# A change to a kernel

A Trainium2 kernel in Tile. Each change is traced through the code before it is run; then its result is given, and at the end why.

## The inputs

From the reference program:

~~~python
D_MODEL = 1024
BATCH = 1
SEQ = 512
DEPTH = 2
CHUNK = 64
N_EVEN = (DEPTH + 1) // 2
N_ODD = DEPTH // 2
EPS = 1e-6
POOL_WINDOWS = (2, 4, 8, 16)
POOL_GROUP = D_MODEL // 8
POOL_WIDTH = POOL_GROUP * len(POOL_WINDOWS)
SC_WIDTH = D_MODEL // 2
SC_GROUPS = 8
CONV_WIDTH = 3
AB_IN = POOL_WIDTH + 3 * SC_WIDTH
AB_OUT = POOL_WIDTH + SC_WIDTH
GLA_HEADS = 4
GLA_DK = D_MODEL // 2
GLA_DV = D_MODEL
GLA_HK = GLA_DK // GLA_HEADS
GLA_HV = GLA_DV // GLA_HEADS
GLA_RANK = 16
GLA_TAU = 16.0
GLA_IN = 2 * GLA_DK + 2 * GLA_DV + GLA_RANK
D_FF = 2816
kernel_name = "hybrid_pool_shortconv_gla_convffn"
_drawn_inputs = setup_inputs
def setup_inputs(seed: int = 0) -> dict:
    key = jax.random.key(seed)
    ks = jax.random.split(key, 24)
    nrm = jax.random.normal
    f = jnp.float32
    return {
        "x": nrm(ks[0], (BATCH, SEQ, D_MODEL), f),
        "mix_norm": 1.0 + 0.02 * nrm(ks[1], (DEPTH, D_MODEL), f),
        "ffn_norm": 1.0 + 0.02 * nrm(ks[2], (DEPTH, D_MODEL), f),
        "ab_w_in": nrm(ks[3], (N_EVEN, D_MODEL, AB_IN), f) * D_MODEL ** -0.5,
        "pool_w": nrm(ks[4], (N_EVEN, len(POOL_WINDOWS), POOL_GROUP, POOL_GROUP), f) * POOL_GROUP ** -0.5,
        "pool_b": 0.02 * nrm(ks[5], (N_EVEN, POOL_WIDTH), f),
        "pool_scale": 1.0 + 0.02 * nrm(ks[6], (N_EVEN, POOL_WIDTH), f),
        "sc_conv_w": nrm(ks[7], (N_EVEN, CONV_WIDTH, SC_WIDTH), f) * CONV_WIDTH ** -0.5,
        "sc_conv_b": 0.02 * nrm(ks[8], (N_EVEN, SC_WIDTH), f),
        "ab_w_out": nrm(ks[9], (N_EVEN, AB_OUT, D_MODEL), f) * AB_OUT ** -0.5,
        "gla_w_in": nrm(ks[10], (N_ODD, D_MODEL, GLA_IN), f) * D_MODEL ** -0.5,
        "gla_w_g2": nrm(ks[11], (N_ODD, GLA_RANK, GLA_DK), f) * GLA_RANK ** -0.5,
        "gla_b_g": 0.1 * nrm(ks[12], (N_ODD, GLA_DK), f),
        "gla_norm": 1.0 + 0.02 * nrm(ks[13], (N_ODD, GLA_HV), f),
        "gla_w_out": nrm(ks[14], (N_ODD, GLA_DV, D_MODEL), f) * GLA_DV ** -0.5,
        "ffn_w_up": nrm(ks[15], (DEPTH, D_MODEL, 2 * D_FF), f) * D_MODEL ** -0.5,
        "ffn_conv_w": nrm(ks[16], (DEPTH, CONV_WIDTH, D_FF), f) * CONV_WIDTH ** -0.5,
        "ffn_conv_b": 0.02 * nrm(ks[17], (DEPTH, D_FF), f),
        "ffn_w_down": nrm(ks[18], (DEPTH, D_FF, D_MODEL), f) * D_FF ** -0.5,
        "final_norm": 1.0 + 0.02 * nrm(ks[19], (D_MODEL,), f),
    }
def setup_inputs(seed=0):
    import zlib
    import numpy as np
    out = dict(_drawn_inputs(seed))
    spreads = {}
    factors = {'ffn_norm': 2.883,
     'pool_b': 3.753,
     'pool_scale': 4.369,
     'sc_conv_b': 4.108,
     'gla_b_g': 3.266,
     'gla_norm': 6.956,
     'ffn_conv_b': 4.32,
     'final_norm': 2.848}
    for name, (base, spread) in spreads.items():
        noise = np.random.default_rng([zlib.crc32(name.encode()), seed]).standard_normal(out[name].shape)
        drawn = base * np.exp(spread * noise) if base else spread * noise
        out[name] = __import__('jax').numpy.asarray(drawn.astype(out[name].dtype))
    for name, factor in factors.items():
        out[name] = (out[name] * factor).astype(out[name].dtype)
    return out
~~~

## The kernel

This version passes the check below. Parts that the changes do not touch are left out, as marked.

~~~python
from contextlib import ExitStack
import concourse.bass as bass
import concourse.tile as tile
from concourse import mybir
from concourse._compat import with_exitstack
F32 = mybir.dt.float32
F32R = mybir.dt.float32r
I32 = mybir.dt.int32
RSQRT_BITS = float(0x5F3759DF)
AF = mybir.ActivationFunctionType
ALU = mybir.AluOpType
P = 128
T = 512
D = 1024
KD = D // P
DFF = 2816
NF = DFF // P
WINDOWS = (2, 4, 8, 16)
CHUNK = 64
NCH = T // CHUNK
NTT = T // P
HEADS = 4
EPS = 1e-6
VG = 1040
RANK = 16
STACK = 96
VG_COLS = (272, 256, 256, 256)
VG_K = ((3, 3, 2), (4, 4), (4, 4), (4, 4))
WBLK = 1024
# ... lines 30 to 36 stand in the diff
HK = KD // 2
QUARTER = HK * P
TILE_ORDER = (0, 4, 1, 5, 2, 6, 3, 7)
UNIT = 1.364
MM = 0.2272
PAIR = 7 * UNIT
PLAIN = 8 * UNIT
NORM = 0.46
PE_AT = {"p1": 0, "p2": 1, "p6": 3, "p5": 5, "p7": 6, "p4": 9, "p3": 11}
LEFT = {
    "p1": ("a1", 0), "p2": ("a1", 1), "p6": ("s2", 0), "p5": ("s31p", 1), "p7": ("s31p", 0), "p4": ("a2", 1),
    "p3": ("a2", 0),
}
# ... lines 50 to 64 stand in the diff
    ("mix0", 8), ("mix1", 8), ("ffn0", 8), ("ffn1", 8), ("fin", 8),
    ("pool_b", 4), ("pool_scale", 4), ("sc_w", 12), ("sc_b", 4),
    ("b_g", 4), ("gnorm", 2),
    ("fw0", 66), ("fw1", 66), ("fb0", 22), ("fb1", 22),
):
    COLS[_name] = _n
    _n += _w
NCOLS = _n
@with_exitstack
def trunk_kernel(ctx, tc, xT, cols, w_first, w_lead, w_ab, w_pool, w_abo, w_vg, w_qk, w_r, w_g2, w_go, w_up, w_dn, w_ds, w_de, out):
    nc = tc.nc
    V, S, G, PE = nc.vector, nc.scalar, nc.gpsimd, nc.tensor
    cp = ctx.enter_context(tc.tile_pool(name="cp", bufs=1))
    big = ctx.enter_context(tc.tile_pool(name="big", bufs=NBIG))
    wp = ctx.enter_context(tc.tile_pool(name="wp", bufs=3))
    wsp = ctx.enter_context(tc.tile_pool(name="wsp", bufs=4))
    hp = ctx.enter_context(tc.tile_pool(name="hp", bufs=2))
    sp = ctx.enter_context(tc.tile_pool(name="sp", bufs=2))
    ps = ctx.enter_context(tc.tile_pool(name="ps", bufs=8, space=bass.MemoryType.PSUM))
    def slot(dt=F32, name="s"):
        return big.tile([P, T], dt, tag="s", name=name)
    stage = {}
    def open_stage(name, bufs=NSIDE):
# ... lines 88 to 90 left out
        stage[name] = stage["stack"].enter_context(tc.tile_pool(name=name, bufs=bufs))
    def side(dt=F32, name="s"):
        return stage["side"].tile([P, T], dt, tag="s", name=name)
    open_stage("side")
    def half(name):
        return hp.tile([P, H], F32, tag="h", name=name)
    def bank(name="ps"):
        return ps.tile([P, T], F32, tag="ps", name=name)
# ... lines 99 to 109 left out
    def lead_load(k0, k1):
        raw = wp.tile([P, WBLK], F32, tag="raw", name="raw_lead")[:, : (k1 - k0) * T]
        src = w_lead[k0 - 1 : k1 - 1].rearrange("k p n -> p k n")
        nc.sync.dma_start(raw.rearrange("p (k n) -> p k n", n=T), src)
        lead.append((raw, k0, k1))
    def x_load(k):
        nc.sync.dma_start(x[k], xT[k * P : (k + 1) * P, :])
    first = wp.tile([P, WBLK], F32, tag="raw", name="raw_lead")[:, : T + KD]
# ... lines 118 to 151 left out
    G.memset(ident, 1.0)
    G.affine_select(ident, ident, [[-1, P]], ALU.is_equal, 0.0, base=0, channel_multiplier=1)
    inv = cp.tile([P, 16], F32, tag="inv", name="inv")
    for t in range(16):
        G.memset(inv[:, t : t + 1], 1.0 / (t + 1))
    def f32(ap):
        return ap.bitcast(F32)
    def split(hi, lo, src):
        S.activation(hi, src, AF.Copy)
        V.tensor_tensor(lo, src, f32(hi), ALU.subtract)
    def down_blocks():
        yield from ((j, k0, kt) for k0, kt in zip(DOWN_AT, DOWN_K) for j in range(4))
        yield from ((j, k0, kt) for j in range(4, KD) for k0, kt in zip(DOWN_AT, DOWN_K))
    def weight_order():
# ... lines 166 to 170 left out
        for l in range(2):
            for j, k0, kt in down_blocks():
                yield w_dn[l, j, :, k0 * P : (k0 + kt) * P], kt, P, SKEW * (l == 1 and j == KD - 1)
            if l == 0:
                off = 0
                for n, ks in zip(VG_COLS, VG_K):
                    for kt in ks:
# ... lines 178 to 186 left out
    def fetch_steps():
        src, kt, n, *skew = next(order)
# ... lines 189 to 191 left out
        raw = wp.tile([P, WBLK], F32, tag="raw", name="raw")[:, :m]
        loads.append(nc.sync.dma_start(raw, src).ins)
        parts = []
        def high():
            parts.append(wsp.tile([P, WPITCH], F32R, tag="hi", name="hi")[:, h0 : h0 + m])
            S.activation(parts[0], raw, AF.Copy)
        def low():
            parts.append(wsp.tile([P, WPITCH], F32R, tag="lo", name="lo")[:, h0 : h0 + m])
            V.tensor_tensor(parts[1], raw, f32(parts[0]), ALU.subtract)
            ready.append([t.rearrange("p (k n) -> p k n", k=kt) for t in parts])
        return high, low
    def fetch():
        high, low = fetch_steps()
        high()
        low()
# ... lines 207 to 224 left out
    def accumulate(out, wh, wl, ah, al, first=True, last=True, step=None, cut=0, loose=False, each=None):
# ... lines 226 to 230 left out
        for i, (w, a) in enumerate(((wh, ah), (wh, al), (wl, ah))):
# ... lines 232 to 251 left out
    def square_acc(k, acc, ts=slice(0, T)):
# ... lines 253 to 258 left out
    def rsqrt_small(dst, ssum, n, width, between=None):
# ... lines 260 to 262 left out
        S.activation(y, ssum, AF.Abs_reciprocal_sqrt, bias=eps_t, scale=1.0 / width)
# ... lines 264 to 268 left out
        V.scalar_tensor_tensor(dst, t, 1.5, y, ALU.add, ALU.mult)
    def norm_wide(acc, width, name="rs"):
# ... lines 271 to 273 left out
        def totals():
            b.append(bank("ss"))
            PE.matmul(b[0], ones_r, ah, start=True, stop=False)
            PE.matmul(b[0], ones_r, al, start=False, stop=True)
        return rs, (
            lambda: S.activation(ah, acc, AF.Copy),
            lambda: V.tensor_tensor(al, acc, f32(ah), ALU.subtract),
# ... lines 281 to 283 left out
            lambda: V.scalar_tensor_tensor(t, b[0], width * EPS, t, ALU.add, ALU.mult),
# ... lines 285 to 287 left out
    def spread_small(y, n):
        b = bank("bc")[:, : n * P]
        for c in range(n):
            PE.matmul(
                b[:, c * P : (c + 1) * P], y[:, c : c + 1].broadcast_to([P, P]), ident, start=True, stop=True
            )
        return b
    def sums(acc, c0=0, n=NTT):
        b = bank("ss")
# ... lines 297 to 299 left out
    def norm_rows(acc, first, second):
        y4 = sp.tile([P, NTT], F32, tag="y4", name="y4")
        rs = slot(name="rs")
        after(first, lambda: rsqrt_small(y4, sums(acc)[:, :NTT], NTT, D))
        after(second, lambda: S.activation(rs, spread_small(y4, NTT), AF.Copy))
        return y4, rs
    def conv_steps(u, wname, bname, j, nj):
        acc = []
        def tap(i):
# ... lines 309 to 311 left out
            else:
                a = acc[0][:, i:]
                V.scalar_tensor_tensor(a, u[:, : T - i], col(wname, (2 - i) * nj + j), a, ALU.mult, ALU.add)
# ... lines 315 to 323 left out
    lo_t, hi_t = slice(0, H), slice(H, T)
    k1, k2 = range(HK), range(HK, KD)
    def mix_parts(i, gname, minus_gain):
        m = {}
        def scale():
            m["x"] = slot(name="xg")
            S.activation(m["x"], x[i], AF.Copy, scale=col(gname, i))
        def first_sum():
# ... lines 332 to 335 left out
            V.tensor_tensor(m["t"][0][:, lo_t], xg[:, lo_t], xg[:, hi_t], ALU.subtract)
        def sums():
            xg, x2 = m["x"], x[i + HK]
            first_sum()
            ta, tb = m["t"]
            gain, minus = col(gname, i + HK), minus_gain[:, i : i + 1]
            V.scalar_tensor_tensor(tb[:, lo_t], x2[:, hi_t], gain, ta[:, lo_t], ALU.mult, ALU.add)
            V.scalar_tensor_tensor(tb[:, hi_t], x2[:, lo_t], minus, tb[:, lo_t], ALU.mult, ALU.add)
            V.scalar_tensor_tensor(ta[:, hi_t], x2[:, hi_t], gain, xg[:, hi_t], ALU.mult, ALU.subtract)
        def high():
            m["h"] = {}
            for n in (1, 0):
                m["h"][n] = slot(F32R, "th")
                S.activation(m["h"][n], m["t"][n], AF.Copy)
        def low():
            parts = {}
            for n in (1, 0):
                lo = slot(F32R, "tl")
                V.tensor_tensor(lo, m["t"][n], f32(m["h"][n]), ALU.subtract)
                parts[n] = m["h"][n], lo
            return parts
        return scale, first_sum, sums, high, low
    def operands(mixed):
        def of_x(ks, ts):
            return [xh[k][:, ts] for k in ks], [xl[k][:, ts] for k in ks]
        def of_mix(n, ts):
            return [mixed[i][n][0][:, ts] for i in k1], [mixed[i][n][1][:, ts] for i in k1]
        return {
            "p1": lambda: of_x(k1, lo_t), "p2": lambda: of_x(k2, lo_t), "p3": lambda: of_x(k2, hi_t),
            "p5": lambda: of_mix(0, lo_t), "p7": lambda: of_mix(0, hi_t),
            "p6": lambda: of_mix(1, lo_t), "p4": lambda: of_mix(1, hi_t),
        }
    events = []
    def at(t, fn):
        events.append((t, len(events), fn))
    planned = (mybir.EngineType.PE, mybir.EngineType.DVE, mybir.EngineType.Activation)
    tail = {}
    def run_plan():
        steps = sorted(events, key=lambda e: e[:2])
        events.clear()
        with tc.manual_schedule(engines=set(planned)):
            for n, (_, _, fn) in enumerate(steps):
# ... lines 378 to 390 left out
    def seven_weights(src, base, pool, sums, behind=False, lead=None, later=0.0, begin=(26.0, 20.0, 15.4, 9.7), early=0.0):
        w = {}
        def load_sum():
            s31 = w["s31"] = stage[pool].tile([P, WBLK], F32, tag="sum", name="s31", bufs=sums)
            part = src[:, None, D : D + QUARTER].broadcast_to([P, 2, QUARTER])
            nc.sync.dma_start(s31.rearrange("p (a n) -> p a n", a=2), part)
        def add_sum():
            part = src.rearrange("p (a n) -> p a n", a=4)[:, 0:4:3, :]
            G.dma_start(w["s31"].rearrange("p (a n) -> p a n", a=2), part, accum_op=ALU.add)
        def load_left():
            w["raw", 0] = wp.tile([P, WBLK], F32, tag="raw", name="raw")
            nc.sync.dma_start(w["raw", 0], src[:, :D])
        def load_right():
            w["raw", 1] = wp.tile([P, WBLK], F32, tag="raw", name="raw")
            nc.sync.dma_start(w["raw", 1][:, QUARTER:], src[:, D + QUARTER :])
        def tiles(kind, wide):
            if wide:
                return wsp.tile([P, WPITCH], F32R, tag=kind, name=kind)[:, SKEW : SKEW + WBLK]
            tag, bufs = "s" + kind[0], 2 if pool == "up" else 1
            return stage[pool].tile([P, T + 64], F32R, tag=tag, name=tag, bufs=bufs)[:, SKEW : SKEW + T]
        def high(name, src, wide=True):
            h = tiles("hi", wide)
            S.activation(h, src(), AF.Copy)
            w[name] = (h, src)
        def low(name, wide=True):
            h, src = w[name]
            lo = tiles("lo", wide)
            V.tensor_tensor(lo, src(), f32(h), ALU.subtract)
            w[name] = (h, lo)
        def s2_sum():
            s2 = w["raw", 1][:, :QUARTER]
            V.scalar_tensor_tensor(
                s2, w["s31"][:, QUARTER:], -1.0, w["raw", 0][:, :QUARTER], ALU.mult, ALU.subtract
            )
        def s4_sum():
            s2 = w["raw", 1][:, :QUARTER]
            V.tensor_tensor(s2, w["raw", 0][:, QUARTER:], s2, ALU.subtract)
        def queued_sum():
            with tc.issue_after(loads[-1]):
                load_sum()
        at(base - begin[0], queued_sum if behind else load_sum)
        at(base - begin[1], add_sum)
        steps = (
            (lambda: high("a1", lambda: w["raw", 0])), (lambda: low("a1")), (lambda: high("s31p", lambda: w["s31"])),
            s2_sum, (lambda: high("s2", lambda: w["raw", 1][:, :QUARTER], False)), (lambda: low("s2", False)),
            s4_sum, (lambda: high("a2", lambda: w["raw", 1])), (lambda: low("s31p")), (lambda: low("a2")),
        )
        when = (-6.75, -4.35, -2.7, -2.4, -1.65, -0.95, -0.3, 1.55, 1.5, 3.3)
# ... lines 439 to 445 stand in the diff
            when = ((-9.5, -7.6, 2.6, -8.3, -7.0, -6.0, -5.3, -4.5, 4.3, -2.6), (-3.9, -1.9, -1.2, -2.4, -1.65, -0.95, -0.3, 2.4, 1.5, 4.6))[lead]
        at(base - (18.0 if lead == 0 else begin[2]), load_left)
        at(base - (13.0 if lead == 0 else begin[3]), load_right)
        for n, (t, step) in enumerate(zip(when, steps)):
            at(base + t + ((0, 0, 1.2, 1.2, 0.6, 0.6)[lead or 0] if 3 <= n <= 6 else later if n == 0 else 0.0) - (early if n < 7 else 0.0), step)
# ... lines 451 to 477 stand in the diff
            b[out] = bank("st" + out)
        piece, side = LEFT[name]
# ... lines 480 to 487 stand in the diff
            for k in range(len(a)):
                PE.matmul(
                    b[out][:, ts], wt[k], a[k],
                    start=first and i == 0 and k == 0, stop=i == 2 and k == len(a) - 1,
                    skip_group_check=True,
                )
    def negated(gname, t):
        minus = sp.tile([P, HK], F32, tag="mg", name="minus_gain", bufs=1)
        at(t, lambda: V.tensor_scalar(minus, colt[:, COLS[gname] + HK : COLS[gname] + KD], -1.0, None, ALU.mult))
        return minus
    def mix_out(name, gname, acc, lead, fetched):
        mixed = [None] * HK
        tile = 3 * KD * MM
# ... lines 501 to 503 left out
        def part(n, ks, first, last):
            if first:
                o[n] = (bank(name), *ready.pop(0))
            out, h, lo = o[n]
            accumulate(out, h[:, ks, :], lo[:, ks, :], y_h[ks], y_l[ks], first, last, loose=True)
        for ks, first in ((slice(0, 6), True), (slice(6, KD), False)):
            for n in range(lead):
                at(t, lambda n=n, ks=ks, first=first: part(n, ks, first, not first))
                t += 3 * (ks.stop - ks.start) * MM
                ends[n] = t
        for n in range(lead, KD):
            at(t, lambda n=n: part(n, slice(0, KD), True, True))
# ... lines 516 to 520 left out
        parts = [mix_parts(i, gname, minus) for i in range(HK)]
        sq = {}
        def outputs(n, j, e):
            def low():
                V.scalar_tensor_tensor(xl[j], x[j], col(gname, j), f32(xh[j]), ALU.mult, ALU.subtract)
            def square():
                sq[n] = acc if n == 0 else slot(name="sq")
                S.activation(sq[n], x[j], AF.Square)
                if 0 < n < KD - 1 and n != 2:
                    G.dma_start(acc if n % 2 else sq[2], sq[n], accum_op=ALU.add)
            def add_square():
                V.tensor_tensor(acc, acc, sq[2], ALU.add)
                V.tensor_tensor(acc, acc, sq[n], ALU.add)
            at(e + 0.1, lambda: V.tensor_tensor(x[j], o[n][0], x[j], ALU.add))
            at(e + 0.9, lambda: S.activation(xh[j], x[j], AF.Copy, scale=col(gname, j)))
            if j < HK:
                at(e + 1.6, parts[j][0])
                at(e + 2.3, square)
                at(e + 1.8, low)
                at(e + 3.0, parts[j][1])
            else:
                _, _, sums, high, split_low = parts[j - HK]
                def done():
                    mixed[j - HK] = split_low()
                at(e + 1.0, sums)
                at(e + 1.9, low)
                at(e + 2.0, high)
# ... lines 548 to 551 left out
        for n, j in enumerate(TILE_ORDER):
            outputs(n, j, ends[n])
        return mixed
    def ffn(l, acc, mixed, finish, ahead, halves_last=False):
        rs, norm = norm_wide(acc, D)
        rhs = {}
        ms = [None] * NF
        def conv_at(j, base, q):
            def tap(i):
                if i == 0:
                    q["tap"] = conv_steps(q["u"], f"fw{l}", f"fb{l}", j, NF)
# ... lines 563 to 570 left out
        def seven(j, base):
# ... lines 572 to 577 left out
            def keep(dst):
                S.activation(dst, b["x"][:, :H], AF.Copy)
            def keep_p1():
                q["k"] = slot(name="kk")
                keep(q["k"][:, lo_t])
# ... lines 583 to 585 left out
            def u_high():
                q["u"] = slot(name="u")
                V.scalar_tensor_tensor(q["u"][:, hi_t], b["yz"][:, hi_t], -1.0, q["k3"], ALU.mult, ALU.subtract)
            def u_scaled():
                V.tensor_tensor(q["u"], q["u"], rs, ALU.mult)
            for name, out, first, ts in (
                ("p1", "x", True, lo_t), ("p2", "yz", True, lo_t), ("p6", "x", False, lo_t), ("p5", "yz", False, hi_t),
                ("p7", "x", False, lo_t), ("p4", "x", False, lo_t), ("p3", "yz", False, hi_t),
            ):
                apart = j in (0, NF - 1)
                if apart and name == "p3":
                    out, first = "w", True
                when = PE_AT_FIRST if j == 0 else PE_AT_LAST if j == NF - 1 else PE_AT
                t = base + when[name] * UNIT + (NORM if j == 0 and when[name] > 4 else 0.0)
                for i in range(3) if j == 0 and name in ("p2", "p3") else (None,):
                    wait = 1.5 * UNIT if (name, i) == ("p2", 2) else (i or 0) * UNIT / 3
                    at(t + wait, lambda a=(name, out, first, ts, i, j == 0 and name in ("p2", "p3")): product(*a))
            late = UNIT + NORM if j == 0 else 0.0
            at(base + 1.45, keep_p1)
            at(base + (5.1 if j == 0 else 5.5 if j < 6 else 6.05), lambda: keep(q["k"][:, hi_t]))
# ... lines 606 to 608 left out
            at(after + 4.1, lambda: S.activation(q["u"][:, lo_t], b["x"][:, :H], AF.Copy, scale=-1.0))
            at(after + 4.5, u_scaled)
            conv_at(j, after, q)
            at(after + 10.4, lambda: V.tensor_tensor(q["k"], b["yz"], q["k"], ALU.add))
            if apart:
                hi_k = lambda: q["k"][:, hi_t]
                at(after + 10.5, lambda: V.tensor_tensor(hi_k(), b["w"][:, hi_t], hi_k(), ALU.add))
# ... lines 616 to 624 left out
        def mix_m(i, t):
            def low_part():
                if i % 2 == 0:
                    mixed_m["b1", i // 2] = slot(F32R, "bh"), slot(F32R, "bl")
                h, lo = [b[:, i % 2 * H : i % 2 * H + H] for b in mixed_m["b1", i // 2]]
                mixed_m["p1", i] = h, lo
                split(h, lo, ms[DOWN_LEFT[i]][:, lo_t])
            def right_part():
                h, lo = slot(F32R, "bh"), slot(F32R, "bl")
                split(h, lo, ms[DOWN_RIGHT[i]])
                mixed_m["p2", i] = h[:, lo_t], lo[:, lo_t]
                mixed_m["p3", i] = h[:, hi_t], lo[:, hi_t]
            def sums():
                m1, m2 = ms[DOWN_LEFT[i]], ms[DOWN_RIGHT[i]]
                V.tensor_tensor(m1[:, lo_t], m1[:, lo_t], m1[:, hi_t], ALU.subtract)
                V.tensor_tensor(m1[:, hi_t], m2[:, hi_t], m1[:, hi_t], ALU.subtract)
                V.tensor_tensor(m2[:, hi_t], m1[:, lo_t], m2[:, hi_t], ALU.add)
                V.tensor_tensor(m2[:, lo_t], m2[:, hi_t], m2[:, lo_t], ALU.subtract)
            def ta_part():
                h, lo = (xh[i], xl[i]) if i < HK else (slot(F32R, "eh"), slot(F32R, "el"))
                split(h, lo, ms[DOWN_LEFT[i]])
                mixed_m["p5", i] = h[:, lo_t], lo[:, lo_t]
                mixed_m["p7", i] = h[:, hi_t], lo[:, hi_t]
            def tb_part():
                h, lo = (xh[HK + i], xl[HK + i]) if i < HK else (slot(F32R, "eh"), slot(F32R, "el"))
                split(h, lo, ms[DOWN_RIGHT[i]])
                mixed_m["p6", i] = h[:, hi_t], lo[:, hi_t]
                mixed_m["p4", i] = h[:, lo_t], lo[:, lo_t]
            at(t, low_part)
            at(t + 0.4, right_part)
            at(t + 1.1, sums)
            at(t + 3.4, ta_part)
            at(t + 4.0, tb_part)
        for t, part in zip((5.9, 6.3, 7.99 * UNIT, 11.5, 12.0, 12.7, 13.4, 14.1), norm):
            at(t, part)
        def gelu_table():
            ready_in = sp.tile([P, 1], F32, tag="warm", name="warm", bufs=1)
            S.activation(ready_in, f32(ones_r)[:, 0:1], AF.Gelu)
        at(16.9, gelu_table)
        seven(0, 0.0)
        base = 5 * UNIT
        for j in range(1, NF):
            seven(j, base)
# ... lines 668 to 677 stand in the diff
            first = j not in o
            if j not in o:
                o[j] = bank("dn")
            accumulate(o[j], h, lo, mh[k0 : k0 + kt], ml[k0 : k0 + kt], first, k0 + kt == NPLAIN, loose=True)
        def down_half(half, k0, kt):
            if half == 0:
                late[k0] = ready.pop(0)
            h, lo = late[k0]
            ts = slice(half * H, half * H + H)
            if k0 == 0:
                o["half"] = bank("dn")
            accumulate(
                o["half"][:, :H], h, lo,
                [m[:, ts] for m in mh[k0 : k0 + kt]], [m[:, ts] for m in ml[k0 : k0 + kt]],
                k0 == 0, k0 + kt == NPLAIN, each=tick,
            )
        def down_seven(p, base):
            w = seven_weights(w_ds[l, p], base, "dn", 2)
            extra = extra_weights(w_de[l, p], base)
            b, q = {}, {}
            def product(name):
                if not ops:
                    for n in LEFT:
                        ops[n] = lambda n=n: [[mixed_m[n, i][e] for i in range(HD)] for e in range(2)]
                b["yz"] = o.get(2 * p)
                out, first, ts = {
                    "p1": ("x", True, lo_t), "p2": ("yz", False, lo_t), "p6": ("x", False, lo_t),
                    "p5": ("z", True, lo_t), "p7": ("x", False, lo_t), "p3": ("yz", False, hi_t),
                    "p4": ("x", False, lo_t),
                }[name]
                seven_product(w, b, ops, name, out, first, ts, extra=extra)
            def keep(tile, ts):
                if tile not in q:
                    q[tile] = slot(name=tile)
                S.activation(q[tile][:, ts], b["x"][:, lo_t], AF.Copy)
            def add_p5(tile):
                V.tensor_tensor(q[tile][:, hi_t], b["z"][:, lo_t], q[tile][:, hi_t], ALU.add)
            for n, name in enumerate(DOWN_SEVEN):
                at(base + n * DOWN_UNIT, lambda name=name: product(name))
            at(base + 1 * DOWN_UNIT + 0.1, lambda: keep("kk", lo_t))
            at(base + 3 * DOWN_UNIT + 0.1, lambda: keep("kk", hi_t))
            at(base + 4 * DOWN_UNIT + 0.2, lambda: add_p5("kk"))
            at(base + 5 * DOWN_UNIT + 0.1, lambda: keep("uu", hi_t))
            at(base + 5 * DOWN_UNIT + 0.6, lambda: add_p5("uu"))
            at(base + 7 * DOWN_UNIT + 0.1, lambda: keep("uu", lo_t))
            return q
        def add_x(j, out, ts=slice(0, T)):
            V.tensor_tensor(out, out, rs[:, ts], ALU.mult)
            V.tensor_tensor(x[j][:, ts], out, x[j][:, ts], ALU.add)
        def add_left(p):
            kk = parts[p]["kk"]
            V.tensor_tensor(kk, o[2 * p], kk, ALU.add)
            add_x(2 * p, kk)
        def add_right(p):
            uu = parts[p]["uu"]
            V.tensor_tensor(uu, o[2 * p + 1], uu, ALU.subtract)
            add_x(2 * p + 1, uu)
        def early_right(p):
# ... lines 736 to 738 left out
            V.tensor_tensor(x[j], x[j], q["uu"], ALU.subtract)
        t = base + 9 * UNIT
        blocks = list(down_blocks())
        parts = {}
        def plain_down(j, n=None):
            nonlocal t
            while blocks and n != 0 and (blocks[0][0] == j or (j == 0 and blocks[0][0] < 4)):
                jj, k0, kt = blocks.pop(0)
                n = n and n - 1
                first = t < base + 9.5 * UNIT
                block(t - 16.0, t - (9.3 if first else 6.0), t - (7.0 if first else 4.5))
                if halves_last and jj == KD - 1:
                    at(t, lambda a=(0, k0, kt): down_half(*a))
                    t += 1.5 * kt * MM
                else:
                    at(t, lambda a=(jj, k0, kt): down(*a))
                    t += 3 * kt * MM
        def sevens(p):
            nonlocal t
            parts[p] = down_seven(p, t)
            t += 7 * DOWN_UNIT
        def done_left(p, late=0.0):
            at(t + late + 0.3, lambda: add_left(p))
            at(t + late + 2.3, lambda: finish(2 * p))
        def done_right(p, t):
            at(t, lambda: add_right(p))
# ... lines 765 to 774 stand in the diff
                at(t + 0.5, lambda: early_right(p))
            else:
                for i in range(KD - 2):
                    at(t + 0.5 + 1.3 * i, lambda i=i: pre_split(i, "mix1"))
            plain_down(j, n)
        if halves_last:
            at(t, lambda: add_x(KD - 1, o["half"][:, :H], lo_t))
            at(t, lambda: finish(KD - 1, 0))
            for k0, kt in zip(DOWN_AT, DOWN_K):
                at(t, lambda a=(1, k0, kt): down_half(*a))
                t += 1.5 * kt * MM
            at(t, lambda: add_x(KD - 1, o["half"][:, :H], hi_t))
            at(t, lambda: finish(KD - 1, 1))
        else:
            done_right(HK - 1, t + 0.3)
        for i in range(ahead):
# ... lines 791 to 793 left out
    pus = [bank("pu") for g in range(4)]
    parts = {}
    def lead_split(n):
        raw, k0, k1 = lead[n]
        hi = wsp.tile([P, WPITCH], F32R, tag="hi", name="hi_lead")[:, : (k1 - k0) * T]
        lo = wsp.tile([P, WPITCH], F32R, tag="lo", name="lo_lead")[:, : (k1 - k0) * T]
        if n < 2:
            for c in (slice(0, 2 * P), slice(2 * P, T)):
                V.tensor_copy(hi[:, c], raw[:, c])
            for c in (slice(0, 2 * P), slice(2 * P, T)):
                V.tensor_tensor(lo[:, c], raw[:, c], f32(hi[:, c]), ALU.subtract)
        else:
            split(hi, lo, raw)
        for k in range(k0, k1):
            parts[k] = [t[:, (k - k0) * T : (k - k0 + 1) * T] for t in (hi, lo)]
    def lead_x(k):
        S.activation(xh[k], x[k], AF.Copy, scale=gains[:, k : k + 1])
        V.scalar_tensor_tensor(xl[k], x[k], gains[:, k : k + 1], f32(xh[k]), ALU.mult, ALU.subtract)
    def lead_products(k):
        for i, (w, a) in enumerate(((0, xh), (1, xh), (0, xl))):
# ... lines 814 to 818 left out
    with tc.manual_schedule(engines=set(planned)):
# ... lines 820 to 838 left out
        rs, norm = norm_wide(acc, D)
# ... lines 840 to 842 left out
        first_pc = bank("pc")
# ... lines 844 to 851 left out
    def pool_front(g, win, pu):
# ... lines 853 to 855 left out
        while sh < win:
            nxt = slot(name="pt")
            S.activation(nxt[:, :sh], cur[:, :sh], AF.Copy)
            V.tensor_tensor(nxt[:, sh:], cur[:, sh:], cur[:, : T - sh], ALU.add)
            cur, sh = nxt, sh * 2
        p = side(name="pp")
        V.scalar_tensor_tensor(p, cur, 1.0 / win, u, ALU.mult, ALU.subtract)
        V.tensor_tensor(p[:, :win], cur[:, :win], inv[:, :win], ALU.mult)
        V.tensor_tensor(p[:, :win], p[:, :win], u[:, :win], ALU.subtract)
        ph = side(F32R, "ph")
        pl = side(F32R, "pl")
        split(ph, pl, p)
        after(3 + 2 * g, lambda: pool_back(g, ph, pl))
    def pool_back(g, ph, pl):
        o = bank("po")
# ... lines 871 to 874 left out
        V.tensor_scalar(ya, o, col("pool_b", g), col("pool_scale", g), ALU.add, ALU.mult)
        split(y_h[g], y_l[g], ya)
    pw_raw = wp.tile([P, WBLK], F32, tag="raw", name="raw_pw")[:, : 4 * P]
    pw_h, pw_l = side(F32R, "pwh"), side(F32R, "pwl")
# ... lines 879 to 882 left out
    for g, win in enumerate(WINDOWS):
# ... lines 884 to 908 left out
    G.memset(starts, 1.0)
    for c in range(NCH):
        G.memset(starts[:, c * CHUNK : c * CHUNK + 1], 0.0)
    maskf = slot(name="maskf")
    G.memset(maskf, 1.0)
    mask3 = maskf.rearrange("p (a c) -> p a c", a=NTT)
    G.affine_select(mask3, mask3, [[0, NTT], [1, P]], ALU.is_ge, 0.0, base=0, channel_multiplier=-1)
    mask = slot(I32, "mask")
    att_t = [slot(name="att") for i in range(2)]
    for i in range(2):
        G.memset(att_t[i], 0.0)
    open_stage("gla")
    def v_tile(c):
        return slot(name="vt") if c == NTT - 1 else stage["gla"].tile([P, T], F32, tag="v", name="vt", bufs=NSIDE - 2)
    vtok = [[v_tile(c) for _ in range(2)] for c in range(NTT)]
    gl = [sp.tile([P, STACK], F32, tag="gl", name="gl", bufs=4) for _ in range(NTT)]
    for c in range(NTT):
        G.memset(gl[c], 0.0)
# ... lines 927 to 938 left out
    def g2_split():
        S.activation(g2, g2_raw, AF.Copy)
        V.tensor_tensor(g2[64:STACK, :], g2_raw[64:STACK, :], f32(g2[64:STACK, :]), ALU.subtract)
    def low_rank():
        gb = bank("glT")
        for c in range(NTT):
            PE.transpose(gb[:STACK, c * P : (c + 1) * P], gl[c], ident)
        S.activation(glT, gb[:STACK, :], AF.Copy)
        V.tensor_tensor(glT[32:64, :], gb[32:64, :], f32(glT[32:64, :]), ALU.subtract)
# ... lines 948 to 957 left out
        S.activation(e, e, AF.Exp, scale=-1.0)
    def log_gate2(h):
        e = heads[h]["e"]
        S.activation(e, e, AF.Ln, bias=1.0)
# ... lines 962 to 981 left out
        S.activation(bc, bc, AF.Exp, scale=1.0 / 16.0)
        S.activation(ek, ek, AF.Exp, scale=1.0 / 16.0)
# ... lines 984 to 989 left out
        h, lo = ready.pop(0)
# ... lines 991 to 1008 left out
    wide = [P, NTT, CHUNK]
# ... lines 1010 to 1113 left out
    def out_gate(h, e, t, split):
# ... lines 1115 to 1117 left out
        def high():
            y_h[i] = slot(F32R, "yh")
            S.activation(y_h[i], sil[i], AF.Copy)
        def low():
            y_l[i] = slot(F32R, "yl")
            V.tensor_tensor(y_l[i], sil[i], f32(y_h[i]), ALU.subtract)
# ... lines 1124 to 1126 left out
    def mix_in_plan(i, t):
        scale, _, sums, high, low = mix_parts(i, "mix1", minus_gain)
# ... lines 1129 to 1148 left out
    for b, (n, ks) in enumerate(zip(VG_COLS, VG_K)):
# ... lines 1150 to 1176 left out
    def pair(src, kind, h, between=None, early=0.0, begin=(26.0, 20.0, 15.4, 9.7), calm=None):
# ... lines 1178 to 1181 left out
        left, right = ("q", "k") if kind == "qk" else ("r", "n")
        def product(name):
            if not pair_ops:
                pair_ops.update(operands(mixed))
            out, first, ts = {
# ... lines 1187 to 1198 left out
            V.tensor_tensor(q[left], b["yz"], q[left], ALU.add)
# ... lines 1200 to 1297 left out
    def last(j, half=None):
# ... lines 1299 to 1301 left out
        if half is None:
            square_acc(j, acc)
            S.activation(x[j], x[j], AF.Copy, scale=col("fin", j))
# ... lines 1305 to 1308 left out
        ts = slice(half * 256, half * 256 + 256)
        sq = slot(name="sq")[:, :256]
        S.activation(sq, x[j][:, ts], AF.Square)
        y2 = sp.tile([P, 2], F32, tag="y2", name="y2")
        b = []
        def part(i, t):
            if not b:
                b.append(bank("ss"))
# ... lines 1317 to 1321 left out
        def root():
            y = sp.tile([P, 2], F32, tag="v2", name="y")
            t = sp.tile([P, 2], F32, tag="t2", name="t")
            S.activation(y, b[0][:, :2], AF.Abs_reciprocal_sqrt, bias=eps_t, scale=1.0 / D)
            V.scalar_tensor_tensor(t, b[0][:, :2], D * EPS, y, ALU.add, ALU.mult)
            V.scalar_tensor_tensor(t, t, -0.5 / D, y, ALU.mult, ALU.mult)
            V.scalar_tensor_tensor(y2, t, 1.5, y, ALU.add, ALU.mult)
        if half == 0:
            S.activation(x[j][:, ts], x[j][:, ts], AF.Copy, scale=col("fin", j))
            def both():
                part(0, acc[:, ts])
# ... lines 1333 to 1341 left out
        V.tensor_scalar(xf, x[j][:, ts], col("fin", j), None, ALU.mult)
        scale_first((4, 6))
        to = [[bank("to") for e in range(2)] for c in range(2)]
        def turn(k):
            for c in range(2):
                at = ts.start + c * P
                src = xf[:, c * P : (c + 1) * P] if k == j else x[k][:, at : at + P]
                PE.transpose(to[c][k // 4][:, k % 4 * P : k % 4 * P + P], src, ident)
        for k in range(5):
            turn(k)
        part(0, acc[:, ts])
# ... lines 1353 to 1356 left out
        for c in range(2):
            res = [slot(name="res") for e in range(2)]
            S.activation(res[0], to[c][0], AF.Copy, scale=y2[:, c : c + 1])
# ... lines 1360 to 1363 left out
    def scale_first(ks):
        ts, b = slice(0, 256), tokens[0]
        for k in ks:
            o3 = x3[:, k : k + 2, ts]
            V.tensor_tensor(o3, o3, b[:, None, :256].broadcast_to([P, 2, 256]), ALU.mult)
            nc.sync.dma_start(first_out[k * P : (k + 2) * P, :].rearrange("(a p) t -> p a t", p=P), o3)
    ffn(1, acc, mixed, last, 0, True)
_OUTS = [((2, D, T // 2), "float32")]
def _blocks(w, n):
    k = w.shape[0] // P
    b = w.shape[1] // n
    return w.reshape(k, P, b, n).transpose(2, 1, 0, 3).reshape(b, P, k * n)
def kernel(**inputs):
    import numpy as np
    import concourse.bacc as _bacc
    from concourse.bass_utils import run_bass_kernel_spmd as _run
    a = {k: np.asarray(v) for k, v in inputs.items()}
    def chunks(v):
        return v.reshape(-1, P).T
# ... lines 1383 to 1390 left out
    vg = np.concatenate([gw[:, 1024:1280], gw[:, 3072:3088], gw[:, 1280:2048]], axis=1).reshape(KD, P, VG)
    parts, c0 = [], 0
    for n, ks in zip(VG_COLS, VG_K):
        k0 = 0
        for kt in ks:
            parts.append(vg[k0 : k0 + kt, :, c0 : c0 + n].transpose(1, 0, 2).reshape(P, kt * n))
# ... lines 1397 to 1402 left out
    for l in range(2):
        b = _blocks(a["ffn_w_up"][l], P)
        up.append(np.concatenate([b[NF:], b[:NF]], axis=2))
    host = {
        "xT": a["x"][0].T,
        "cols": cols,
        "w_first": np.concatenate([chunks(a["mix_norm"][0]), a["ab_w_in"][0][:P, : 4 * P]], axis=1),
        "w_lead": a["ab_w_in"][0][P:, : 4 * P].reshape(KD - 1, P, 4 * P),
        "w_ab": _blocks(a["ab_w_in"][0][:, 4 * P :], P),
        "w_pool": a["pool_w"][0].transpose(1, 0, 2).reshape(P, 4 * P),
        "w_abo": _blocks(a["ab_w_out"][0], P),
        "w_vg": np.concatenate(parts, axis=1),
        "w_qk": np.concatenate([_blocks(gw[:, :512], P), _blocks(gw[:, 512:1024], P)], axis=2),
        "w_r": _blocks(gw[:, 2048:3072], P).reshape(HEADS, 2, P, D).transpose(0, 2, 1, 3).reshape(HEADS, P, 2 * D),
        "w_g2": g2,
        "w_go": _blocks(a["gla_w_out"][0], P),
        "w_up": np.stack(up),
        "w_dn": np.stack([_blocks(a["ffn_w_down"][l][: NPLAIN * P], P) for l in range(2)]),
        "w_ds": np.stack([
            _blocks(a["ffn_w_down"][l][NPLAIN * P : NPLAIN * P + D], P).reshape(HK, 2, P, D).transpose(0, 2, 1, 3).reshape(HK, P, 2 * D)
# ... lines 1423 to 1433 stand in the diff
        arrays[f"in_{name}"] = v
        args.append(nc.dram_tensor(f"in_{name}", v.shape, mybir.dt.from_np(v.dtype), kind="ExternalInput").ap())
    for i, (shape, dtype) in enumerate(_OUTS):
        dt = mybir.dt.from_np(np.dtype(dtype))
        args.append(nc.dram_tensor(f"out_{i}", shape, dt, kind="ExternalOutput").ap())
    with tile.TileContext(nc) as tc:
        trunk_kernel(tc, *args)
    r = _run(nc, [arrays], core_ids=[0])
    o = r.results[0]["out_0"]
    return np.concatenate([o[0].T, o[1].reshape(T // 2, D)])[None]
~~~

## The check

Each version is built for the chip and then run in the instruction-level simulator with its race detector on. The run must end, and the outputs must be finite and agree with the reference within bounds. A version can fail by a data race, a semaphore race, a deadlock, NaN or inf, wrong values, a read of memory that it has not written, or a refusal by the build. The simulator fills memory that was never written with NaN and refuses most reads of bytes that still belong to an earlier tile. Tile gives a tile its slot at its first write; tiles of one tag take their slots in the order in which the code first writes them, while other ready work may be reordered; a deadlock over slots is found when the kernel is built.

## Change 1, to the kernel above

~~~diff
--- before.py
+++ after.py
@@ -30,7 +30,7 @@
 WPITCH = WBLK + 64
 SKEW = 19
 VG_SKEW = 48
-NBIG = 45
+NBIG = 48
 NSIDE = 8
 AHEAD = 1
 H = T // 2
@@ -50,15 +50,17 @@
 DOWN_SEVEN = ("p1", "p2", "p6", "p5", "p7", "p3", "p4")
 PE_AT_FIRST = {"p1": 0, "p2": 1, "p3": 2, "p6": 3, "p5": 4, "p7": 7, "p4": 9}
 PE_AT_LAST = {"p1": 0, "p2": 1, "p6": 3, "p5": 5, "p7": 6, "p3": 7, "p4": 8}
-HD = HK + 1
+HD = HK + 2
 NPLAIN = NF - 2 * HD
-DOWN_K = (6, 6)
-DOWN_AT = (0, 6)
+DOWN_K = (5, 5)
+DOWN_AT = (0, 5)
+EXTRA = 2 * P
 DOWN_UNIT = UNIT * HD / HK
-EXTRA_AT = {"a1": 0, "s31p": 2, "s2": 4, "a2": 5}
-DOWN_LEFT = [NPLAIN + i for i in range(HK)] + [NF - 2]
-DOWN_RIGHT = [NPLAIN + HK + i for i in range(HK)] + [NF - 1]
+EXTRA_AT = {"a1": (0, 0), "s31p": (0, 2), "s2": (1, 0), "a2": (1, 1)}
+DOWN_LEFT = [NPLAIN + i for i in range(HK)] + [NF - 4, NF - 3]
+DOWN_RIGHT = [NPLAIN + HK + i for i in range(HK)] + [NF - 2, NF - 1]
 NDOWN = 6
+MIXT = (12.0, 19.0, 26.0, 32.0, 38.0, 44.0)
 COLS = {}
 _n = 0
 for _name, _w in (
@@ -439,7 +441,7 @@
         if pool == "up":
             when = (*when[:7], *((2.2, 1.5, 4.4) if lead is not None else (0.4, 1.5, 3.3)))
         if pool == "dn":
-            when = (-4.0, -2.9, 0.1, -2.6, -2.0, -0.7, -0.1, 2.5, 1.4, 4.5)
+            when = (-4.0, -2.9, 1.0, -2.6, -2.0, -0.7, -0.1, 4.3, 2.8, 5.6)
         if pool == "gla":
             when = (-6.75, -4.35, -2.1, -1.6, -0.9, -0.2, 0.5, 4.4, 1.5, 5.3)
         if lead is not None and lead < 2:
@@ -451,27 +453,32 @@
         return w
     def extra_weights(src, base):
         e = {}
+        blocks = src.rearrange("p (a n) -> p a n", a=4)
         def load():
-            e["raw"] = wp.tile([P, WBLK], F32, tag="raw", name="raw_e")[:, : 7 * P]
-            nc.sync.dma_start(e["raw"][:, : 2 * P], src[:, : 2 * P])
-            e["r"] = e["raw"].rearrange("p (a n) -> p a n", n=P)
-            nc.sync.dma_start(e["r"][:, 2:4, :], src[:, None, 2 * P : 3 * P].broadcast_to([P, 2, P]))
-            nc.sync.dma_start(e["r"][:, 6, :], src[:, 3 * P :])
+            raw = e["raw"] = wp.tile([P, WBLK], F32, tag="raw", name="raw_e")
+            nc.sync.dma_start(raw[:, : 2 * EXTRA], src[:, : 2 * EXTRA])
+            e["s31"] = raw[:, 2 * EXTRA :].rearrange("p (a n) -> p a n", a=2)
+            nc.sync.dma_start(e["s31"], blocks[:, 2:3, :].broadcast_to([P, 2, EXTRA]))
+        def add_sum():
+            G.dma_start(e["s31"], blocks[:, 0:4:3, :], accum_op=ALU.add)
         def sums():
-            r = e["r"]
-            V.tensor_tensor(r[:, 2:4, :], r[:, 2:4, :], r[:, 0:7:6, :], ALU.add)
-            V.scalar_tensor_tensor(r[:, 4, :], r[:, 3, :], -1.0, r[:, 0, :], ALU.mult, ALU.subtract)
-            V.tensor_tensor(r[:, 5, :], r[:, 1, :], r[:, 4, :], ALU.subtract)
-        def high():
-            e["hi"] = wsp.tile([P, WPITCH], F32R, tag="hi", name="hi_e")[:, SKEW : SKEW + 7 * P]
-            S.activation(e["hi"], e["raw"], AF.Copy)
-        def low():
-            e["lo"] = wsp.tile([P, WPITCH], F32R, tag="lo", name="lo_e")[:, SKEW : SKEW + 7 * P]
-            V.tensor_tensor(e["lo"], e["raw"], f32(e["hi"]), ALU.subtract)
-        at(base - 12.0, load)
-        at(base - 7.0, sums)
-        at(base - 3.0, high)
-        at(base - 1.7, low)
+            r = e["raw"]
+            V.scalar_tensor_tensor(r[:, :EXTRA], r[:, 3 * EXTRA :], -1.0, r[:, :EXTRA], ALU.mult, ALU.subtract)
+            V.tensor_tensor(r[:, EXTRA : 2 * EXTRA], r[:, EXTRA : 2 * EXTRA], r[:, :EXTRA], ALU.subtract)
+            nc.sync.dma_start(r[:, 2 * EXTRA : 3 * EXTRA], src[:, 3 * EXTRA :])
+        def high(i, wide):
+            e["hi", i] = wsp.tile([P, WPITCH], F32R, tag="hi", name="hi_e")[:, SKEW : SKEW + wide]
+            S.activation(e["hi", i], e["raw"][:, :wide], AF.Copy)
+        def low(i, wide):
+            e["lo", i] = wsp.tile([P, WPITCH], F32R, tag="lo", name="lo_e")[:, SKEW : SKEW + wide]
+            V.tensor_tensor(e["lo", i], e["raw"][:, :wide], f32(e["hi", i]), ALU.subtract)
+        at(base - 14.0, load)
+        at(base - 9.0, add_sum)
+        at(base - 3.0, lambda: high(0, WBLK))
+        at(base - 1.7, lambda: low(0, WBLK))
+        at(base - 1.5, sums)
+        at(base + 0.9, lambda: high(1, 3 * EXTRA))
+        at(base + 2.2, lambda: low(1, 3 * EXTRA))
         return e
     def seven_product(w, b, ops, name, out, first, ts, only=None, low_last=False, extra=None):
         if out not in b:
@@ -480,8 +487,9 @@
         ks = [slice(side * QUARTER + k * P, side * QUARTER + (k + 1) * P) for k in range(HK)]
         h, lo = [[t[:, c] for c in ks] for t in w[piece]]
         if extra:
-            c = (EXTRA_AT[piece] + side) * P
-            h, lo = h + [extra["hi"][:, c : c + P]], lo + [extra["lo"][:, c : c + P]]
+            i, c = EXTRA_AT[piece]
+            ks = [slice((c + side) * EXTRA + k * P, (c + side) * EXTRA + (k + 1) * P) for k in range(HD - HK)]
+            h, lo = [x0 + [extra[e, i][:, c] for c in ks] for x0, e in ((h, "hi"), (lo, "lo"))]
         ah, al = ops[name]()
         for i in range(3) if only is None else (only,):
             wt, a = ((h, ah), (lo, ah), (h, al))[i] if low_last else ((h, ah), (h, al), (lo, ah))[i]
@@ -668,10 +676,10 @@
             base += PAIR + NORM * (j == 1)
         base -= PAIR
         at(base + 5.6, lambda: open_stage("dn", NDOWN))
-        for t in (5.8, 6.6, 8.0, 10.3, 10.9, 11.5, 14.5, 15.2, 16.4, 17.6, 18.3, 19.0):
+        for t in (5.8, 6.6, 8.0, 10.3, 10.9, 13.8, 16.4, 18.0, 19.5, 21.0):
             at(base + t, split_m)
         for i in range(HD):
-            mix_m(i, base + 20.5 + 6.2 * i)
+            mix_m(i, base + MIXT[i])
         o, late, ops = {}, {}, {}
         def down(j, k0, kt):
             h, lo = ready.pop(0)
@@ -765,10 +773,10 @@
             at(t + 2.4, lambda: finish(2 * p + 1))
         plain_down(0)
         plain_down(4)
-        plain_down(5, 1)
-        for p, (j, n) in enumerate(((5, 1), (6, 1), (6, 1), (7, 2))):
+        plain_down(5)
+        for p, (j, n) in enumerate(((6, 1), (6, 1), (7, 0), (7, 2))):
             sevens(p)
-            done_left(p, 4.2 if n == 1 else 0.0)
+            done_left(p, 3.6 if n == 1 else 0.0)
             if p < HK - 1:
                 done_right(p, t + 1.5 * n * NPLAIN * MM + 3.2)
             elif halves_last:
@@ -1423,11 +1431,11 @@
             for l in range(2)
         ]),
         "w_de": np.stack([
-            _blocks(a["ffn_w_down"][l][NPLAIN * P + D :], P).reshape(HK, 2, P, 2 * P).transpose(0, 2, 1, 3).reshape(HK, P, 4 * P)
+            _blocks(a["ffn_w_down"][l][NPLAIN * P + D :], P).reshape(HK, 2, P, 4 * P).transpose(0, 2, 1, 3).reshape(HK, P, 8 * P)
             for l in range(2)
         ]),
     }
-    nc = _bacc.Bacc("TRN2", target_bir_lowering=False, num_devices=1, dynamic_dma_scratch_size=8192)
+    nc = _bacc.Bacc("TRN2", target_bir_lowering=False, num_devices=1, dynamic_dma_scratch_size=2048)
     arrays, args = {}, []
     for name, v in host.items():
         v = np.ascontiguousarray(v)
~~~

### Trace

1. Hunks in order.
- NBIG 45→48: three more [P,512] fp32 slots in `big`.
- HD 4+1→6; NPLAIN 12→10; DOWN_K/DOWN_AT (5,5)/(0,5); EXTRA=256; DOWN_UNIT 2.046; EXTRA_AT becomes pairs; new DOWN_LEFT/RIGHT; MIXT.
- The `dn` timing tuple moves.
- `extra_weights` is rewritten: raw_e filled to 1024 columns, an accumulating DMA, a third load, two hi/lo pairs.
- `seven_product` appends two extra blocks per operand.
- Ten `split_m` times; `mix_m` times come from MIXT.
- Plain/seven interleave changes (PSUM bank order).
- Host `w_de` gets 8P columns; DMA scratch 8192→2048.

2. Row coverage. NPLAIN=10, so `w_dn` covers k-tiles 0..9, `w_ds` 10..17, and `w_de` the last 2816−2304=512 rows, tiles 18..21. DOWN_LEFT=[10,11,12,13,18,19] and DOWN_RIGHT=[14,15,16,17,20,21] have six entries each, and every tile appears once. `_blocks` of 512 rows gives (8,P,512), and the reshape gives (4,P,1024), which matches the host text. Quarters of 256: a0 = even output, tiles 18,19; a1 = even, 20,21; a2 = odd, 18,19; a3 = odd, 20,21. Left and right agree with the lists.

3. Is the new algebra the main one? Main: s31=(a2+a0, a2+a3), s2=−s31[1]−a0, s4=a1−s2, and piece "a2" is [s4,a3]. Extra: `blocks[:, 2:3, :]` broadcast over raw[512:1024], then `blocks[:, 0:4:3, :]` adds a0 and a3. `high(0, WBLK)` captures a0,a1,s31[0],s31[1]. `sums` puts −raw[768:]−a0 in raw[:256], then a1−s2 in raw[256:512], then loads a3 into raw[512:768]. `high(1, 768)` captures s2,s4,a3.

4. Indices. p1 ("a1",0): (0,0), c=0: a0. p2: 256: a1. p7 ("s31p",0): (0,2), 512: s31[0]. p5: 768: s31[1]. p6 ("s2",0): (1,0), 0. p3 ("a2",0): (1,1), 256: s4. p4: 512: a3. Each adds HD−HK=2 blocks of P, so `h` has six entries and `ops` gives `range(HD)`, six. The comprehension uses `c for c in ks` after `ks` was rebound and `h, lo` were already sliced. Start/stop flags follow len(a)=6.

5. Does the in-place reuse of raw_e race? On the tile: load, accumulate (G), high0 −3.0, low0 −1.7, sums −1.5, DMA a3, high1 +0.9, low1 +2.2. All views belong to one tile, so Tile traces the RAW and WAR edges, including the DMA after the readers of raw[512:768] and after the SWDGE add. Accumulating from GpSimd is the legal engine by the Trainium skill's DMA page, which also demands a wait between an accumulate and another access to the same bytes; those edges give that. The operands of `sums` are all fp32 in SBUF. The product p6 at base+4.09 follows high1/low1; p1 at base follows high0/low0. The dictionary keys exist by then.

6. raw slots (3). Relative to B0: L0 −15.4, E0 −14, R0 −9.7, block 6a −1.68, L1 +2.33, E1 +3.73, R1 +8.03. Releases: L0 −0.1, E0 +2.2, R0 +5.6, 6a +9.8. 6a's load waits for `s4_sum` at −0.1, and it precedes E0's a3 DMA (−1.5) in the plan. Could that close a cycle? `s4_sum` needs the s2 split and L0, R0, s31, none of which need E0's third load; DVE reaches low1 only at +2.2. No cycle. The middle trip: 6b load at B1−1.68 has the same pattern. The n=0 gap, B3=B2+14.32: L3 at B2−1.08 waits for L2 (−0.1); E3 at +0.32 waits for low1 of E2 (+2.2) and is first consumed at B3−9; R3 waits for R2 (+5.6), consumed at B3−2.6=B2+11.7. The last trip, 7a: waits for L3, consumed at B3+8.3. These all stay ordered.

7. hi slots (4): a1 −4, e0 −3, e1 +0.9, s31p +1.0, a2 +4.3, next block high at 14.32−6=+8.3. At a2, a1's release is p2 (event +2.05). At +8.3 the four live are e0,s31p,e1,a2; p7 is queued on PE at +8.18, just before, and needs only earlier ACT work (`keep("kk", hi_t)` +6.24). That is a stall, narrow but no deadlock. lo: a2 +5.6, block +9.8, looser. n=0: a1 at B2+10.3 and e0 at +11.3 fit beside e1,a2. 7b at +11.7 has e1,a2,7a: four. For halves, 7b at +10: the same. `sum` bufs 2: s31 for B3 starts at B1+6.1, after the release of B1's at +2.8.

8. PSUM banks. Before seven 0: o0..o5, then x,z: eight. `plain_down(6,1)` after it opens o6: z was released by `add_p5("uu")` at 5·DOWN_UNIT+0.6, so it fits. x1 at t+3.41 follows x0's release at t+0.1; live are o0..o6,x1=8. z1 at t+3.41+6.14 follows add_left(0) at t+3.9 and add_right(0) at t+6.6. Sevens 2 and 3 have fewer. o6 is complete (both blocks) before seven 3 reads it as `yz`.

9. `plain_down(7,0)`: `n != 0` fails at once, so no block is consumed; `done_right(2, t+3.2)` reads o5, done early. `plain_down(7,2)` takes the two left. `n and n - 1` with None stays None for `plain_down(5)`. k0+kt=10=NPLAIN stops each group.

10. `split_m`: five before t=base+12.28, the first down needing mh[0:5]; the other five by 21.0, before base+25.9. Ten calls match NPLAIN, though its body is left out. `mix_m(0)` at 12.0 overwrites xh[0] at 15.4; the last up product event is p4 at 10.9 (8·UNIT). `mix_m(5)` at 44 reads ms[19] and ms[21], about where the last m was read before (45.3). Seven 0 begins at base+9·UNIT+12·3.41=53.2, after 48. b1 for i=5 is created by i=4.

11. Slots of `big` late in ffn: mh/ml go 24→20, b tiles 16→18, e tiles 4→8: net +2, against +3 slots. Where mh/ml live is in left-out lines, so the total cannot be formed.

12. Space: three slots add 3·2048=6144 bytes per partition; the scratch returns 8192−2048=6144. Net zero; no printed pool grew otherwise. Is 2048 enough for SWDGE? The largest printed GpSimd DMA has 128·2=256 runs, about 16 per engine against 128 entries of 16 bytes. The Trainium skill warns of too many descriptors for the carveout but gives no limit for this size; by this count it fits.

13. Weighing: no printed line produces a fault. The riskiest new access is the reload of a3 into raw_e while the first split still reads it; `low(0, WBLK)` at −1.7 precedes `sums`, and the same tile carries the edge. Remaining risks are a slot deadlock in `big` through hidden `split_m` placement, and the small scratch. The forecast is a pass.

Verdict before the run: it passes the check (chance of passing: 77 in 100).

### Result

The version passed the check.

## Why change 1 passed

A near version deadlocked:

~~~text
DeadlockException: Deadlock detected!
Tile s31_4609 (needed by I-4610, InstDMACopy from kernel.py::397) is waiting for a slot of tag 'sum' of pool 'dn' (bufs=2); all of that tag's slots are held by s31_4331, s31_4455.
Tile raw_e_4493 (needed by I-4494, InstDMACopy from kernel.py::463) is waiting for a slot of tag 'raw' of pool 'wp' (bufs=3); all of that tag's slots are held by raw_4418, raw_4483, raw_e_4430.
If the tiles on a line above must be live at the same time, raise bufs= for their tag or give some of them another tag.
  line 1454, in kernel: with tile.TileContext(nc) as tc:
~~~

From that version to this one (the hunks that bear on the fault; 7 others are left out):

~~~diff
--- before.py
+++ after.py
@@ -455,33 +456,28 @@
         blocks = src.rearrange("p (a n) -> p a n", a=4)
         def load():
-            e["raw", 0] = wp.tile([P, WBLK], F32, tag="raw", name="raw_e")
-            nc.sync.dma_start(e["raw", 0][:, : 2 * EXTRA], src[:, : 2 * EXTRA])
-            e["s31"] = e["raw", 0][:, 2 * EXTRA :].rearrange("p (a n) -> p a n", a=2)
+            raw = e["raw"] = wp.tile([P, WBLK], F32, tag="raw", name="raw_e")
+            nc.sync.dma_start(raw[:, : 2 * EXTRA], src[:, : 2 * EXTRA])
+            e["s31"] = raw[:, 2 * EXTRA :].rearrange("p (a n) -> p a n", a=2)
             nc.sync.dma_start(e["s31"], blocks[:, 2:3, :].broadcast_to([P, 2, EXTRA]))
-        def load_right():
-            e["raw", 1] = wp.tile([P, WBLK], F32, tag="raw", name="raw_e")[:, : 3 * EXTRA]
-            nc.sync.dma_start(e["raw", 1][:, 2 * EXTRA :], src[:, 3 * EXTRA :])
         def add_sum():
             G.dma_start(e["s31"], blocks[:, 0:4:3, :], accum_op=ALU.add)
         def sums():
-            r, left = e["raw", 1], e["raw", 0]
-            V.scalar_tensor_tensor(r[:, :EXTRA], left[:, 3 * EXTRA :], -1.0, left[:, :EXTRA], ALU.mult, ALU.subtract)
-            V.tensor_tensor(r[:, EXTRA : 2 * EXTRA], left[:, EXTRA : 2 * EXTRA], r[:, :EXTRA], ALU.subtract)
-        def high(i):
-            wide = e["raw", i].shape[1]
+            r = e["raw"]
+            V.scalar_tensor_tensor(r[:, :EXTRA], r[:, 3 * EXTRA :], -1.0, r[:, :EXTRA], ALU.mult, ALU.subtract)
+            V.tensor_tensor(r[:, EXTRA : 2 * EXTRA], r[:, EXTRA : 2 * EXTRA], r[:, :EXTRA], ALU.subtract)
+            nc.sync.dma_start(r[:, 2 * EXTRA : 3 * EXTRA], src[:, 3 * EXTRA :])
+        def high(i, wide):
             e["hi", i] = wsp.tile([P, WPITCH], F32R, tag="hi", name="hi_e")[:, SKEW : SKEW + wide]
-            S.activation(e["hi", i], e["raw", i], AF.Copy)
-        def low(i):
-            wide = e["raw", i].shape[1]
+            S.activation(e["hi", i], e["raw"][:, :wide], AF.Copy)
+        def low(i, wide):
             e["lo", i] = wsp.tile([P, WPITCH], F32R, tag="lo", name="lo_e")[:, SKEW : SKEW + wide]
-            V.tensor_tensor(e["lo", i], e["raw", i], f32(e["hi", i]), ALU.subtract)
+            V.tensor_tensor(e["lo", i], e["raw"][:, :wide], f32(e["hi", i]), ALU.subtract)
         at(base - 14.0, load)
-        at(base - 10.0, add_sum)
-        at(base - 8.0, load_right)
-        at(base - 4.5, sums)
-        at(base - 3.0, lambda: high(0))
-        at(base - 1.7, lambda: low(0))
-        at(base - 1.2, lambda: high(1))
-        at(base + 0.3, lambda: low(1))
+        at(base - 9.0, add_sum)
+        at(base - 3.0, lambda: high(0, WBLK))
+        at(base - 1.7, lambda: low(0, WBLK))
+        at(base - 1.5, sums)
+        at(base + 0.9, lambda: high(1, 3 * EXTRA))
+        at(base + 2.2, lambda: low(1, 3 * EXTRA))
         return e
     def seven_product(w, b, ops, name, out, first, ts, only=None, low_last=False, extra=None):
~~~

The easiest place to break is tag `raw`, which has three slots. One seven takes two of them in `load_left` and `load_right` of `seven_weights`, so the extras can hold only one.

The near version took two: `e["raw", 0]` in `load` and `e["raw", 1]` in its own `load_right`. By the hunk's numbering the message's `kernel.py::463` is that second tile's DMA. It waits while raw_4418, raw_e_4430 and raw_4483 hold all three slots, likely the main left, the first extra and the main right. DVE then meets `sums` at base-4.5, which writes its sums into `e["raw", 1]` and so needs that tile's slot. The left tile's last reader, `s4_sum` at base-0.1, and the extra's `low(0)` at base-1.7 come later on the same engine, so nothing frees a slot. The s31_4609 line is likely a consequence, since its holders need later DVE work too.

This version writes the sums in place, `V.scalar_tensor_tensor(r[:, :EXTRA], r[:, 3 * EXTRA :], -1.0, ...)`, and reloads a3 into `r[:, 2 * EXTRA : 3 * EXTRA]` of the same tile. `sums` at -1.5 follows `low(0, WBLK)` at -1.7, so the split has read the old bytes. A seven needs three raw tiles. The next plain block's load can wait for `s4_sum`, which needs nothing behind that load. The deciding rule, a new tile waits until a slot of its tag is released, comes from the message.

The trace in hindsight. Step 6 decided it: three raw tiles per seven, with each later load waiting on a release that needs nothing behind it. Steps 5 and 13 close the in-place reload, the price of dropping the fourth tile. The trace did not say that a second extra tile would exceed the three slots. Step 11 left the total of `big` open because of left-out lines, and step 12 counted about 16 runs per engine against 128 entries without a stated limit. The result settles that the slots and space build and that the values agree in the simulator. Whether a scratch of 2048 suffices on a chip is not run.

To carry over. When a change adds staging tiles to a shared tag, count the tiles that one unit of work holds before its first release, and check that an engine whose order `tc.manual_schedule` fixes meets no access to the waiting tile ahead of the readers that free a slot.
